# Two-layer trunk with gated FFNs, short convolution and differential attention

A Trainium2 kernel in Tile, and a series of changes to it. Each change is traced through the code, then its result is given.

`trunk` keeps the 512 tokens as four residual tiles `h[t]` of 128 rows. Weights arrive in pairs by DMA, and ScalarE and VectorE split each one into an F32R high part and a low part, so that a projection is three matmuls per block; `Ahead` issues these loads and splits as slots come free. `Later` holds back the transposes that build the next transposed activation, so that they are written between matmuls. PSUM is three `acc` tiles and one `tp` tile of two banks each. Attention runs 32 head-and-block steps as a software pipeline in which scores with softmax, combination, transposes and values belong to different steps, and Tile's dependences and slots order the engines.

## The reference

~~~python
import math
import jax, jax.numpy as jnp
from jax import lax
import numpy as np
D_MODEL = 1024
BATCH = 1
SEQ = 512
DEPTH = 2
N_A_LAYERS = DEPTH // 2
N_B_LAYERS = DEPTH - N_A_LAYERS
HEAD_DIM = 64
N_HEADS = D_MODEL // (2 * HEAD_DIM)
D_FF = 2816
CONV_WIDTH = 3
Q_BLOCK = 128
NORM_EPS = 1e-6
kernel_name = "yoco_shortconv_diffattn_macaron"
def rmsnorm(x, g):
    xf = x.astype(jnp.float32)
    y = xf * lax.rsqrt(jnp.mean(xf * xf, axis=-1, keepdims=True) + NORM_EPS)
    return (y * g.astype(jnp.float32)).astype(x.dtype)
def swiglu(x, w_gu, w_down):
    gate, up = jnp.split(x @ w_gu, 2, axis=-1)
    return (jax.nn.silu(gate) * up) @ w_down
def short_gated_conv(xn, w_in, conv_k, w_out):
    b_gate, c_gate, z = jnp.split(xn @ w_in, 3, axis=-1)
    u = c_gate * z
    rhs = conv_k[:, None, :].astype(u.dtype)
    conv = lax.conv_general_dilated(
        u, rhs, window_strides=(1,), padding=[(CONV_WIDTH - 1, 0)],
        dimension_numbers=('NWC', 'WIO', 'NWC'), feature_group_count=u.shape[-1])
    return (b_gate * conv) @ w_out
def alibi_slopes(n_heads):
    return 2.0 ** (-8.0 * jnp.arange(1, n_heads + 1, dtype=jnp.float32) / n_heads)
def shared_kv(h, kv_norm_g, w_kv):
    Bsz, S, _ = h.shape
    k_flat, v_flat = jnp.split(rmsnorm(h, kv_norm_g) @ w_kv, 2, axis=-1)
    k = k_flat.reshape(Bsz, S, N_HEADS, 2, HEAD_DIM)
    v = v_flat.reshape(Bsz, S, N_HEADS, 2 * HEAD_DIM)
    return k, v
def diff_attention(xn, k, v, w_q, lam_params, subln_g, w_o, lambda_init):
    Bsz, S, _ = xn.shape
    q = (xn @ w_q).reshape(Bsz, S, N_HEADS, 2, HEAD_DIM)
    lp = lam_params.astype(jnp.float32)
    lam = jnp.exp(jnp.sum(lp[0] * lp[1])) - jnp.exp(jnp.sum(lp[2] * lp[3])) + lambda_init
    scale = HEAD_DIM ** -0.5
    n_blocks = S // Q_BLOCK
    q_blocks = q.reshape(Bsz, n_blocks, Q_BLOCK, N_HEADS, 2, HEAD_DIM).swapaxes(0, 1)
    slopes = alibi_slopes(N_HEADS)
    kpos = jnp.arange(S)
    def one_block(args):
        q_blk, start = args
        qpos = start + jnp.arange(Q_BLOCK)
        dist = (qpos[:, None] - kpos[None, :]).astype(jnp.float32)
        s = jnp.einsum('bqhcd,bkhcd->bhcqk', q_blk, k,
                       preferred_element_type=jnp.float32) * scale
        s = s - slopes[None, :, None, None, None] * dist
        s = jnp.where(dist >= 0, s, -jnp.inf)
        p = jax.nn.softmax(s, axis=-1)
        a = p[:, :, 0] - lam * p[:, :, 1]
        return jnp.einsum('bhqk,bkhe->bqhe', a, v)
    o = lax.map(one_block, (q_blocks, jnp.arange(n_blocks) * Q_BLOCK))
    o = o.swapaxes(0, 1).reshape(Bsz, S, N_HEADS, 2 * HEAD_DIM).astype(jnp.float32)
    o = o * lax.rsqrt(jnp.mean(o * o, axis=-1, keepdims=True) + NORM_EPS)
    o = o * subln_g.astype(jnp.float32) * (1.0 - lambda_init)
    return o.reshape(Bsz, S, N_HEADS * 2 * HEAD_DIM).astype(xn.dtype) @ w_o
def setup_inputs(seed: int = 0) -> dict:
    key = jax.random.key(seed)
    ks = jax.random.split(key, 16)
    D = D_MODEL
    nrm = lambda k, shape, fan_in: jax.random.normal(k, shape, jnp.float32) * fan_in ** -0.5
    x = jax.random.normal(ks[0], (BATCH, SEQ, D), jnp.float32)
    ffn_w_gu = nrm(ks[1], (DEPTH, 2, D, 2 * D_FF), D)
    ffn_w_down = nrm(ks[2], (DEPTH, 2, D_FF, D), D_FF)
    norm_g = 1.0 + 0.05 * jax.random.normal(ks[3], (DEPTH, 6, D), jnp.float32)
    conv_w_in = nrm(ks[4], (N_A_LAYERS, D, 3 * D), D)
    conv_k = nrm(ks[5], (N_A_LAYERS, CONV_WIDTH, D), CONV_WIDTH)
    conv_w_out = nrm(ks[6], (N_A_LAYERS, D, D), D)
    kv_norm_g = 1.0 + 0.05 * jax.random.normal(ks[7], (D,), jnp.float32)
    w_kv = nrm(ks[8], (D, 2 * D), D)
    attn_w_q = nrm(ks[9], (N_B_LAYERS, D, D), D)
    attn_lambda = 0.1 * jax.random.normal(ks[10], (N_B_LAYERS, 4, HEAD_DIM), jnp.float32)
    attn_subln_g = 1.0 + 0.05 * jax.random.normal(ks[11], (N_B_LAYERS, 2 * HEAD_DIM), jnp.float32)
    attn_w_o = nrm(ks[12], (N_B_LAYERS, D, D), D)
    return {"x": x, "ffn_w_gu": ffn_w_gu, "ffn_w_down": ffn_w_down, "norm_g": norm_g,
            "conv_w_in": conv_w_in, "conv_k": conv_k, "conv_w_out": conv_w_out,
            "kv_norm_g": kv_norm_g, "w_kv": w_kv, "attn_w_q": attn_w_q,
            "attn_lambda": attn_lambda, "attn_subln_g": attn_subln_g, "attn_w_o": attn_w_o}
def reference(x, ffn_w_gu, ffn_w_down, norm_g, conv_w_in, conv_k, conv_w_out,
              kv_norm_g, w_kv, attn_w_q, attn_lambda, attn_subln_g, attn_w_o):
    h = x
    k = v = None
    for l in range(DEPTH):
        g = norm_g[l]
        if l == N_A_LAYERS:
            k, v = shared_kv(h, kv_norm_g, w_kv)
        h = h + 0.5 * rmsnorm(swiglu(rmsnorm(h, g[0]), ffn_w_gu[l, 0], ffn_w_down[l, 0]), g[1])
        xn = rmsnorm(h, g[2])
        if l < N_A_LAYERS:
            mix = short_gated_conv(xn, conv_w_in[l], conv_k[l], conv_w_out[l])
        else:
            j = l - N_A_LAYERS
            lambda_init = 0.8 - 0.6 * math.exp(-0.3 * l)
            mix = diff_attention(xn, k, v, attn_w_q[j], attn_lambda[j],
                                 attn_subln_g[j], attn_w_o[j], lambda_init)
        h = h + rmsnorm(mix, g[3])
        h = h + 0.5 * rmsnorm(swiglu(rmsnorm(h, g[4]), ffn_w_gu[l, 1], ffn_w_down[l, 1]), g[5])
    return h
_drawn_inputs = setup_inputs
def setup_inputs(seed=0):
    import zlib
    import numpy as np
    out = dict(_drawn_inputs(seed))
    spreads = {}
    factors = {}
    for name, (base, spread) in spreads.items():
        noise = np.random.default_rng([zlib.crc32(name.encode()), seed]).standard_normal(out[name].shape)
        drawn = base * np.exp(spread * noise) if base else spread * noise
        out[name] = __import__('jax').numpy.asarray(drawn.astype(out[name].dtype))
    for name, factor in factors.items():
        out[name] = (out[name] * factor).astype(out[name].dtype)
    return out
~~~

## The kernel

This version passes the check below.

~~~python
import math
from contextlib import ExitStack
import concourse.bass as bass
import concourse.tile as tile
from concourse import mybir
from concourse._compat import with_exitstack
from concourse.masks import make_identity
F32 = mybir.dt.float32
F32R = mybir.dt.float32r
BF16 = mybir.dt.bfloat16
I32 = mybir.dt.int32
AF = mybir.ActivationFunctionType
ALU = mybir.AluOpType
PSUM = bass.MemoryType.PSUM
DRAM = bass.MemoryType.DRAM
P = 128
D = 1024
S = 512
NT = S // P
KT = D // P
NF = 2816 // P
NH = 8
HD = 64
EPS = 1e-6
LAMBDA_INIT = 0.8 - 0.6 * math.exp(-0.3 * 1)
MASKED = 1e36
WBUFS = 7
TAIL = 6
STAG = 3
CHAIN = 8.5
CHAIN_GAP = 5.0
FIRST = slice(0, 256)
SECOND = slice(256, 512)
ALL = slice(0, 512)
class Ahead:
    def __init__(self, make, bufs, count=None):
        self.make, self.bufs, self.count = make, bufs, count
        self.items, self.closed = [], set()
    def pump(self, upto=None):
        while self.count is None or len(self.items) < self.count:
            i = len(self.items)
            if upto is not None and i > upto:
                return
            if i >= self.bufs and (i - self.bufs) not in self.closed:
                return
            self.items.append(self.make(i))
    def get(self, i):
        self.pump(i if i >= len(self.items) else -1)
        return self.items[i]
    def done(self, i):
        self.closed.add(i)
        self.items[i] = None
        self.pump()
class Later:
    def __init__(self):
        self.now, self.queue = 0.0, []
    def tick(self, dt):
        self.now += dt
        while self.queue and self.queue[0][0] <= self.now:
            self.queue.pop(0)[1]()
    def add(self, delay, gap, fn):
        due = self.now + delay
        if self.queue:
            due = max(due, self.queue[-1][0] + gap)
        self.queue.append((due, fn))
    def keep(self, n):
        while len(self.queue) > n:
            self.queue.pop(0)[1]()
@with_exitstack
def trunk(ctx, tc, x, gu, dn, norm_g, cin, ck, cout, kvg, wk, wv, wq, lamp, subg, wo, out):
    nc = tc.nc
    const = ctx.enter_context(tc.tile_pool(name="const", bufs=1))
    hpool = ctx.enter_context(tc.tile_pool(name="hpool", bufs=1))
    xpool = ctx.enter_context(tc.tile_pool(name="xpool", bufs=1))
    wpool = ctx.enter_context(tc.tile_pool(name="wpool", bufs=1))
    work = ctx.enter_context(tc.tile_pool(name="work", bufs=1))
    psum = ctx.enter_context(tc.tile_pool(name="psum", bufs=1, space=PSUM))
    dram = ctx.enter_context(tc.tile_pool(name="dram", bufs=1, space=DRAM))
    later = Later()
    def acc_tile(name):
        return psum.tile([P, 2, 512], F32, tag="acc", bufs=3, name=name)
    def tp_tile(name):
        return psum.tile([P, 2, 512], F32, tag="tp", bufs=1, name=name)
    def col_pairs(ap):
        return [ap[i].rearrange("p u k c -> p u (k c)") for i in range(ap.shape[0])]
    def row_pairs(ap):
        v = ap.rearrange("(n u p) d -> n p u d", u=2, p=P)
        return [v[i] for i in range(v.shape[0])]
    pairs, base = [], {}
    def stream(key, srcs):
        base[key] = 2 * len(pairs)
        pairs.extend(srcs)
    stream("gu00", col_pairs(gu[0, 0]))
    stream("dn00", row_pairs(dn[0, 0]))
    stream("cin", col_pairs(cin))
    stream("cout", row_pairs(cout))
    stream("gu01", col_pairs(gu[0, 1]))
    stream("dn01", row_pairs(dn[0, 1]))
    stream("k", col_pairs(wk))
    stream("v", row_pairs(wv))
    stream("gu10", col_pairs(gu[1, 0]))
    stream("dn10", row_pairs(dn[1, 0]))
    stream("q", col_pairs(wq))
    stream("wo", row_pairs(wo))
    stream("gu11", col_pairs(gu[1, 1]))
    stream("dn11", row_pairs(dn[1, 1]))
    def load_pair(i):
        raw = wpool.tile([P, 2, D], F32, tag="raw", bufs=2, name="raw")
        nc.sync.dma_start(raw, pairs[i])
        return raw
    raws = Ahead(load_pair, 2, len(pairs))
    def split_unit(i):
        raw = raws.get(i // 2)[:, i % 2, :]
        hi = wpool.tile([P, D], F32R, tag="whi", bufs=WBUFS, name="whi")
        lo = wpool.tile([P, D], F32R, tag="wlo", bufs=WBUFS, name="wlo")
        nc.scalar.activation(hi, raw, AF.Copy)
        nc.vector.tensor_tensor(lo, raw, hi.bitcast(F32), ALU.subtract)
        if i % 2:
            raws.done(i // 2)
        return hi, lo
    weights = Ahead(split_unit, WBUFS, 2 * len(pairs))
    def proj(o, key, u, xk, cols, ks=range(KT)):
        hi, lo = weights.get(base[key] + u)
        n = cols.stop - cols.start
        for k in ks:
            c = slice(k * P, (k + 1) * P)
            xh, xl = xk(k)
            for a, b in ((hi, xh), (hi, xl), (lo, xh)):
                nc.tensor.matmul(o[:, cols], a[:, c], b[:, cols],
                                 start=(k == 0 and b is xh and a is hi), stop=(k == KT - 1 and a is lo))
            later.tick(3 * 0.21 * n / 512)
    def close(key, u):
        weights.done(base[key] + u)
    def two_then_two(nf, tail, stag):
        seq = [(f, t) for f in range(nf - tail) for t in range(NT)]
        for g in ((0, 1), (2, 3)):
            seq += [(f, t) for f in range(nf - tail, nf - stag) for t in g]
            for t in g:
                seq += [(f, t) for f in range(nf - stag, nf)] + [(None, t)]
        return seq
    def down(key, seq, parts, finish, tp_token=0, bufs=3):
        first, last, used = {}, {}, {}
        for n, (f, t) in enumerate(seq):
            if f is not None:
                first.setdefault(t, f)
                last[t], used[f] = f, n
        items, item_of, end_of = [], {}, {}
        open_items = {}
        for n, (f, t) in enumerate(seq):
            if f is None:
                continue
            it = open_items.get(f)
            if it is None or (bufs < NH and n - end_of[it] > 8):
                it = open_items[f] = len(items)
                items.append((f, []))
            items[it][1].append(t)
            item_of[n], end_of[it] = it, n
        ring = Ahead(lambda i: parts(items[i][0], items[i][1]), bufs, len(items))
        y = {}
        for n, (f, t) in enumerate(seq):
            if f is None:
                finish(t, y[t])
                continue
            if t not in y:
                if t >= 2:
                    later.keep(0)
                y[t] = tp_tile("y") if t == tp_token else acc_tile("y")
            hi, lo = weights.get(base[key] + f)
            ph, pl = ring.get(item_of[n])(t)
            for a, b in ((ph, hi), (ph, lo), (pl, hi)):
                for c in range(2):
                    nc.tensor.matmul(y[t][:, c, :], a, b[:, c * 512:(c + 1) * 512],
                                     start=(f == first[t] and a is ph and b is hi),
                                     stop=(f == last[t] and a is pl))
            later.tick(6 * 0.216)
            if end_of[item_of[n]] == n:
                ring.done(item_of[n])
            if used[f] == n:
                close(key, f)
    ident = const.tile([P, P], F32, name="ident")
    make_identity(nc, ident)
    mhalf = const.tile([P, 1], F32, name="mhalf")
    nc.gpsimd.memset(mhalf, -0.5)
    lp = const.tile([P, 4, HD], F32, name="lp")
    le = const.tile([P, 2], F32, name="le")
    lj = const.tile([P, HD], F32, name="lj")
    sg = const.tile([P, P], F32, name="sg")
    nlam = const.tile([P, 1], F32, name="nlam")
    dist = const.tile([P, S], F32, name="dist")
    def lambda_constants():
        nc.sync.dma_start(lp, lamp.partition_broadcast(P))
        nc.sync.dma_start(sg, subg.partition_broadcast(P))
        for j in range(2):
            nc.vector.tensor_tensor_reduce(out=lj, in0=lp[:, 2 * j, :], in1=lp[:, 2 * j + 1, :], op0=ALU.mult,
                                           op1=ALU.add, scale=1.0, scalar=0.0, accum_out=le[:, j:j + 1])
        nc.scalar.activation(le, le, AF.Exp)
        nc.vector.tensor_tensor(nlam, le[:, 1:2], le[:, 0:1], ALU.subtract)
        nc.vector.tensor_scalar(nlam, nlam, -LAMBDA_INIT, None, ALU.add)
        nc.vector.tensor_scalar(sg, sg, 1.0 - LAMBDA_INIT, None, ALU.mult)
    def distances():
        dist_i = work.tile([P, S], I32, tag="tmp", bufs=2, name="dist_i")
        nc.gpsimd.iota(dist_i, pattern=[[-1, S]], base=S - P, channel_multiplier=1)
        nc.vector.tensor_copy(dist, dist_i)
        nc.gpsimd.affine_select(out=dist, in_=dist, pattern=[[-1, S]], compare_op=ALU.is_ge, fill=MASKED,
                                base=S - P, channel_multiplier=1)
    h = [hpool.tile([P, D], F32, name=f"h{t}") for t in range(NT)]
    def bcast(row, tag):
        g = work.tile([P, D], F32, tag=tag, bufs=1, name=tag)
        nc.sync.dma_start(g, row.partition_broadcast(P))
        return g
    def rstd(src, n, half=False, scale=1.0):
        junk = work.tile([P, D], BF16, tag="junk", bufs=1, name="junk")
        ss = work.tile([P, 1], F32, tag="ss", bufs=4, name="ss")
        nc.scalar.activation(junk[:, :n], src, AF.Square, scale=scale, accum_out=ss)
        m = 4.0 if half else 1.0
        b = work.tile([P, 1], F32, tag="rb", bufs=4, name="rb")
        nc.gpsimd.tensor_scalar(b, ss, m / n, m * EPS, ALU.mult, ALU.add)
        r = work.tile([P, 1], F32, tag="rs", bufs=4, name="rs")
        nc.gpsimd.tensor_tensor(r, b, mhalf, ALU.pow)
        return r
    def post_norm(t, y, g, half):
        yv = y.rearrange("p a b -> p (a b)")
        r = rstd(yv, D, half)
        tmp = work.tile([P, D], F32, tag="tmp", bufs=2, name="tmp")
        nc.vector.scalar_tensor_tensor(tmp, yv, r, g, ALU.mult, ALU.mult)
        nc.vector.tensor_tensor(h[t], h[t], tmp, ALU.add)
    def new_xT():
        hi = xpool.tile([P, KT, S], F32R, tag="xhi", name="xhi")
        lo = xpool.tile([P, KT, S], F32R, tag="xlo", name="xlo")
        return hi, lo
    def split(hi, lo, src):
        nc.scalar.activation(hi, src, AF.Copy)
        nc.vector.tensor_tensor(lo, src, hi.bitcast(F32), ALU.subtract)
    def to_xT(xT):
        return lambda ps, cols: split(xT[0][:, :, cols], xT[1][:, :, cols], ps)
    def pre_norm(t, targets, delay, ps_tile=tp_tile):
        r = rstd(h[t], D)
        for g, put in targets:
            xn = work.tile([P, D], F32, tag="tmp", bufs=2, name="xn")
            nc.vector.scalar_tensor_tensor(xn, h[t], r, g, ALU.mult, ALU.mult)
            def transposes(xn=xn, put=put):
                ps = ps_tile("xps").rearrange("p a (b c) -> p (a b) c", c=P)
                for k in range(KT):
                    nc.tensor.transpose(ps[:, k, :], xn[:, k * P:(k + 1) * P], ident)
                put(ps, slice(t * P, (t + 1) * P))
            later.add(delay, CHAIN_GAP, transposes)
    def by_halves(jobs, n):
        later.keep(2)
        for j in jobs[:n]:
            j(FIRST)
        later.keep(0)
        for j in jobs[:n]:
            j(SECOND)
        for j in jobs[n:]:
            j(ALL)
    def xk_of(xT):
        return lambda k: (xT[0][:, k, :], xT[1][:, k, :])
    def raw_blocks(pool):
        blocks = {}
        def place(f):
            if f // KT not in blocks:
                blocks[f // KT] = pool.tile([P, KT, S], F32, tag="praw", bufs=3, name="praw")
            return blocks[f // KT][:, f % KT, :]
        return place
    def raw_parts(pool, praws):
        def parts(f, toks):
            a, n = toks[0] * P, len(toks) * P
            ps = pool.tile([P, 2, S], F32R, tag="psp", bufs=3, name="psp")
            split(ps[:, 0, :n], ps[:, 1, :n], praws[f][:, a:a + n])
            def at(t):
                c = slice(t * P - a, (t + 1) * P - a)
                return ps[:, 0, c], ps[:, 1, c]
            return at
        return parts
    def ffn(pool, l, i, xT, finish, halves=3):
        key = f"{l}{i}"
        praws = [None] * NF
        place = raw_blocks(pool)
        tiles = {}
        def job(f):
            def go(cols):
                if f not in tiles:
                    tiles[f] = acc_tile("gu")
                ps = tiles[f]
                for s in range(2):
                    proj(ps[:, s, :], "gu" + key, 2 * f + s, xk_of(xT), cols)
                    if cols.stop == S:
                        close("gu" + key, 2 * f + s)
                if cols.stop == S:
                    sil = pool.tile([P, S], F32, tag="sil", bufs=2, name="sil")
                    nc.scalar.activation(sil, ps[:, 0, :], AF.Silu)
                    praws[f] = place(f)
                    nc.vector.tensor_tensor(praws[f], sil, ps[:, 1, :], ALU.mult)
            return go
        by_halves([job(f) for f in range(NF)], halves)
        g_post = bcast(norm_g[l, 1 if i == 0 else 5], "gpost")
        st = finish()
        down("dn" + key, two_then_two(NF, TAIL, STAG), raw_parts(pool, praws), lambda t, y: st(t, y, g_post, True))
    def conv(pool, xT, finish):
        taps = const.tile([P, KT, 3], F32, name="taps")
        nc.sync.dma_start(taps, ck)
        praws = [None] * KT
        place, place_u = raw_blocks(pool), raw_blocks(pool)
        tiles = {}
        def job_cz(ch):
            def go(cols):
                if ch not in tiles:
                    tiles[ch] = acc_tile("cz")
                ps = tiles[ch]
                for s in range(2):
                    proj(ps[:, s, :], "cin", 3 * ch + s, xk_of(xT), cols)
                    if cols.stop == S:
                        close("cin", 3 * ch + s)
                if cols.stop == S:
                    c = pool.tile([P, S], F32, tag="sil", bufs=2, name="c")
                    nc.scalar.activation(c, ps[:, 0, :], AF.Copy)
                    u = place_u(ch)
                    nc.vector.tensor_tensor(u, c, ps[:, 1, :], ALU.mult)
                    cv = place(ch)
                    nc.vector.tensor_scalar(cv, u, taps[:, ch, 2:3], None, ALU.mult)
                    for sh in (1, 2):
                        nc.vector.scalar_tensor_tensor(cv[:, sh:], u[:, :S - sh], taps[:, ch, 2 - sh:3 - sh],
                                                       cv[:, sh:], ALU.mult, ALU.add)
                    praws[ch] = cv
            return go
        def job_b(ch):
            def go(cols):
                if (ch, "b") not in tiles:
                    tiles[ch, "b"] = acc_tile("b")
                ps = tiles[ch, "b"][:, 0, :]
                proj(ps, "cin", 3 * ch + 2, xk_of(xT), cols)
                if cols.stop == S:
                    close("cin", 3 * ch + 2)
                    nc.vector.tensor_tensor(praws[ch], praws[ch], ps, ALU.mult)
            return go
        jobs = []
        for ch in range(KT):
            jobs += [job_cz(ch), job_b(ch)]
        by_halves(jobs, 3)
        g_post = bcast(norm_g[0, 3], "gpost")
        st = finish()
        down("cout", two_then_two(KT, TAIL, STAG), raw_parts(pool, praws), lambda t, y: st(t, y, g_post, False))
    holder = {}
    def next_xT(row, make=new_xT, tp_token=0):
        def finish():
            g = bcast(row, "gpre")
            holder["xT"] = make()
            targets = [(g, to_xT(holder["xT"]))]
            def go(t, y, g_post, half):
                post_norm(t, y, g_post, half)
                pre_norm(t, targets, CHAIN, acc_tile if t < 2 and tp_token == 3 else tp_tile)
            return go
        return finish
    def store():
        def go(t, y, g_post, half):
            post_norm(t, y, g_post, half)
            nc.sync.dma_start(out[t * P:(t + 1) * P, :], h[t])
        return go
    kscr = dram.tile([NH, P, 2, S], F32, name="kscr")
    vscr = dram.tile([NT, P, D], F32, name="vscr")
    def kv_xT(pool):
        return tuple(pool.tile([P, KT, S], F32R, tag="praw", bufs=3, name="xkv") for _ in range(2))
    def shared_kv(pool, xkv):
        tiles = {}
        def job(hd):
            def go(cols):
                pr = hd // 2
                if pr not in tiles:
                    tiles[pr] = acc_tile("kps")
                ps = tiles[pr][:, hd % 2, :]
                proj(ps, "k", hd, xk_of(xkv), cols)
                if cols.stop == S:
                    close("k", hd)
                    kk = pool.tile([P, 2, S], F32R, tag="psp", bufs=3, name="kk")
                    split(kk[:, 0, :], kk[:, 1, :], ps)
                    nc.gpsimd.dma_start(kscr[hd], kk.bitcast(F32))
            return go
        by_halves([job(hd) for hd in range(6)], 6)
        distances()
        g = bcast(norm_g[1, 0], "gpre")
        holder["xT"] = new_xT()
        for t in range(NT):
            if t % 2 == 0:
                job(6 + t // 2)(ALL)
                later.keep(0)
            pre_norm(t, [(g, to_xT(holder["xT"]))], CHAIN)
        later.keep(0)
        def parts(f, toks):
            def at(t):
                c = slice(t * P, (t + 1) * P)
                return xkv[0][:, f, c], xkv[1][:, f, c]
            return at
        def finish(t, y):
            for n in range(2):
                vs = pool.tile([P, S], F32, tag="sil", bufs=2, name="vs")
                if n == 0:
                    nc.scalar.activation(vs, y[:, n, :], AF.Copy)
                else:
                    nc.vector.tensor_copy(vs, y[:, n, :])
                nc.gpsimd.dma_start(vscr[t][:, n * S:(n + 1) * S], vs)
        down("v", two_then_two(KT, TAIL, STAG), parts, finish)
    def attention(xT, finish):
        with tc.tile_pool(name="att", bufs=1, reuse_waits="tile") as pool:
            tiles, qs, ks, vs = {}, {}, {}, {}
            early = 5
            def q_tile(hd):
                pr = hd // 2 if hd < early else hd
                if hd >= early:
                    return spare
                if pr not in tiles:
                    tiles[pr] = acc_tile("qps")
                return tiles[pr][:, hd % 2 if hd < early else 0, :]
            def q_done(hd):
                close("q", hd)
                ps = q_tile(hd)
                q = pool.tile([P, 2, S], F32R, tag="q", bufs=early, name="q")
                nc.scalar.activation(q[:, 0, :], ps, AF.Copy, scale=-HD ** -0.5)
                nc.vector.scalar_tensor_tensor(q[:, 1, :], ps, -HD ** -0.5, q[:, 0, :].bitcast(F32),
                                               ALU.mult, ALU.subtract)
                qs[hd] = q
            def q_job(hd):
                def go(cols):
                    proj(q_tile(hd), "q", hd, xk_of(xT), cols)
                    if cols.stop == S:
                        q_done(hd)
                return go
            def load_k(hd):
                kt = pool.tile([P, 2, S], F32R, tag="k", bufs=2, name="k")
                nc.sync.dma_start(kt.bitcast(F32), kscr[hd])
                bias = pool.tile([P, S], F32, tag="bias", bufs=2, name="bias")
                nc.gpsimd.tensor_scalar(bias, dist, 2.0 ** -(hd + 1), 0.0, ALU.mult, ALU.add)
                ks[hd] = kt, bias
            def load_v(hd):
                vs[hd] = pool.tile([P, NT, P], F32, tag="v", bufs=2, name="v")
                nc.sync.dma_start(vs[hd], vscr[:, :, hd * P:(hd + 1) * P].rearrange("t p e -> p t e"))
            load_k(0)
            by_halves([q_job(hd) for hd in range(early)], early)
            lambda_constants()
            tp, misc = tp_tile("att_ps"), acc_tile("att_ps2")
            trs, av, spare = (tp[:, 0, :], misc[:, 1, :]), tp[:, 1, :], misc[:, 0, :]
            on, oT = {}, {}
            steps = [(hd, i) for hd in range(NH) for i in range(NT)]
            st = [{} for _ in steps]
            def scores(n):
                hd, i = steps[n]
                kt = ks[hd][0]
                rows, nn = slice(i * P, (i + 1) * P), max((i + 1) * P, 256)
                ps = acc_tile("sc")
                for c in range(2):
                    part = slice(c * HD, (c + 1) * HD)
                    for j, (a, b) in enumerate(((0, 0), (0, 1), (1, 0))):
                        nc.tensor.matmul(ps[:, c, :nn], qs[hd][part, a, rows], kt[part, b, :nn],
                                         start=(j == 0), stop=(j == 2))
                st[n]["ps"] = ps
            def biased(n):
                hd, i = steps[n]
                w = (i + 1) * P
                s = pool.tile([P, 2, S], F32, tag="s", bufs=2, name="s") if n % 2 else \
                    work.tile([P, 2, S], F32, tag="tmp", bufs=2, name="s")
                m = pool.tile([P, 2], F32, tag="m", bufs=4, name="m")
                for c in range(2):
                    nc.vector.tensor_tensor_reduce(out=s[:, c, :w], in0=ks[hd][1][:, S - w:], in1=st[n]["ps"][:, c, :w],
                                                   op0=ALU.add, op1=ALU.min, scale=1.0, scalar=3e38,
                                                   accum_out=m[:, c:c + 1])
                st[n]["s"], st[n]["m"] = s, m
            def exps(n):
                w = (steps[n][1] + 1) * P
                s, m = st[n]["s"], st[n]["m"]
                z = pool.tile([P, 2], F32, tag="z", bufs=4, name="z")
                for c in range(2):
                    nc.scalar.activation(s[:, c, :w], s[:, c, :w], AF.Exp, bias=m[:, c:c + 1], scale=-1.0,
                                         accum_out=z[:, c:c + 1])
                st[n]["z"] = z
            def combined(n):
                w = (steps[n][1] + 1) * P
                s, z = st[n]["s"], st[n]["z"]
                r = pool.tile([P, 2], F32, tag="r", bufs=8, name="r")
                nc.vector.reciprocal(r, z)
                gm = pool.tile([P, 1], F32, tag="gm", bufs=4, name="gm")
                nc.vector.scalar_tensor_tensor(gm, z[:, 0:1], r[:, 1:2], nlam, ALU.mult, ALU.mult)
                a = pool.tile([P, S], F32, tag="a", bufs=4, name="a")
                nc.vector.scalar_tensor_tensor(a[:, :w], s[:, 1, :w], gm, s[:, 0, :w], ALU.mult, ALU.add)
                st[n]["a"], st[n]["r"] = a, r
            def transposed(n):
                w, tr = (steps[n][1] + 1) * P, trs[n % 2]
                for j in range(w // P):
                    c = slice(j * P, (j + 1) * P)
                    nc.tensor.transpose(tr[:, c], st[n]["a"][:, c], ident)
                at = pool.tile([P, S], F32, tag="at", bufs=3, name="at")
                nc.scalar.activation(at[:, :w], tr[:, :w], AF.Copy)
                st[n]["at"] = at
            def values(n):
                hd, i = steps[n]
                o = av[:, i * P:(i + 1) * P]
                for j in range(i + 1):
                    nc.tensor.matmul(o, st[n]["at"][:, j * P:(j + 1) * P], vs[hd][:, j, :],
                                     start=(j == 0), stop=(j == i))
                r0 = st[n]["r"][:, 0:1]
                rr = pool.tile([P, 1], F32, tag="rr", bufs=4, name="rr")
                nc.gpsimd.tensor_tensor(rr, rstd(o, P, scale=r0), r0, ALU.mult)
                st[n]["rs"] = rr
            def normed(n):
                hd, i = steps[n]
                if hd not in on:
                    on[hd] = pool.tile([P, S], F32, tag="on", bufs=3, name="on")
                nc.vector.scalar_tensor_tensor(on[hd][:, i * P:(i + 1) * P], av[:, i * P:(i + 1) * P],
                                               st[n]["rs"], sg, ALU.mult, ALU.mult)
                st[n].clear()
            def o_transposes(hd):
                if "t" not in oT:
                    oT["t"] = new_xT()
                hi, lo = oT["t"]
                for i in range(NT):
                    nc.tensor.transpose(spare[:, i * P:(i + 1) * P], on[hd][:, i * P:(i + 1) * P], ident)
                split(hi[:, hd, :], lo[:, hd, :], spare)
            N = len(steps)
            L_COMB = 1
            OT_AT = (12, 13, 17, 21, 25, 29)
            def iteration(n):
                ok = lambda d: 0 <= n - d < N
                if ok(L_COMB):
                    combined(n - L_COMB)
                if ok(L_COMB + 1):
                    transposed(n - L_COMB - 1)
                if ok(L_COMB + 2):
                    values(n - L_COMB - 2)
                if ok(0):
                    scores(n)
                    biased(n)
                    exps(n)
                if ok(L_COMB + 3):
                    normed(n - L_COMB - 3)
            for n in range(N):
                hd, i = steps[n]
                if i == 0:
                    if hd + 1 < NH:
                        load_k(hd + 1)
                    load_v(hd)
                iteration(n)
                nq = early + hd
                if nq < NH:
                    proj(q_tile(nq), "q", nq, xk_of(xT), ALL, range(2 * i, 2 * i + 2))
                    if i == NT - 1:
                        q_done(nq)
                if n in OT_AT:
                    o_transposes(OT_AT.index(n))
            for n in range(N, N + L_COMB + 4):
                later.add(0.0, 2.6, lambda n=n: iteration(n))
                if n == N:
                    later.add(0.0, 0.0, lambda: o_transposes(NH - 2))
            later.add(0.0, 2.6, lambda: o_transposes(NH - 1))
            g_post = bcast(norm_g[1, 3], "gpost")
            st_next = finish()
            def parts(f, toks):
                def at(t):
                    c = slice(t * P, (t + 1) * P)
                    hi, lo = oT["t"]
                    return hi[:, f, c], lo[:, f, c]
                return at
            seq = [(f, t) for f in range(6) for t in (0, 1)] + [(f, t) for f in (0, 1) for t in (2, 3)]
            for t in (0, 1):
                seq += [(f, t) for f in (6, 7)] + [(None, t)]
            seq += [(f, t) for f in range(2, 6) for t in (2, 3)]
            for t in (2, 3):
                seq += [(f, t) for f in (6, 7)] + [(None, t)]
            down("wo", seq, parts, lambda t, y: st_next(t, y, g_post, False), tp_token=3, bufs=NH)
    for t in range(NT):
        nc.sync.dma_start(h[t], x[t * P:(t + 1) * P, :])
        if t == 1:
            g0 = bcast(norm_g[0, 0], "gpre")
            raws.get(0)
    raws.pump()
    holder["xT"] = new_xT()
    for t in range(NT):
        pre_norm(t, [(g0, to_xT(holder["xT"]))], 0.0)
        later.keep(1)
    weights.pump()
    with tc.tile_pool(name="big0", bufs=1, reuse_waits="tile") as pool:
        ffn(pool, 0, 0, holder["xT"], next_xT(norm_g[0, 2]))
        conv(pool, holder["xT"], next_xT(norm_g[0, 4]))
        ffn(pool, 0, 1, holder["xT"], next_xT(kvg, lambda: kv_xT(pool)))
        shared_kv(pool, holder["xT"])
        ffn(pool, 1, 0, holder["xT"], next_xT(norm_g[1, 2]), halves=0)
    attention(holder["xT"], next_xT(norm_g[1, 4], tp_token=3))
    with tc.tile_pool(name="big1", bufs=1, reuse_waits="tile") as pool:
        ffn(pool, 1, 1, holder["xT"], store)
def _col(w):
    import numpy as np
    n = w.shape[1] // P
    return np.ascontiguousarray(w.reshape(KT, P, n // 2, 2, P).transpose(2, 1, 3, 0, 4))
def kernel(**inputs):
    import numpy as np
    import concourse.bacc as bacc
    from concourse.bass_utils import run_bass_kernel_spmd
    v = {k: np.asarray(a) for k, a in inputs.items()}
    x = np.ascontiguousarray(v["x"].reshape(S, D))
    w = v["ffn_w_gu"]
    F = NF * P
    gu = np.empty((2, 2, NF, P, 2, KT, P), w.dtype)
    for l in range(2):
        for i in range(2):
            for s in range(2):
                part = w[l, i][:, s * F:(s + 1) * F].reshape(KT, P, NF, P)
                gu[l, i, :, :, s] = part.transpose(2, 1, 0, 3)
    ci = v["conv_w_in"][0]
    order = []
    for ch in range(KT):
        order += [D + ch * P, 2 * D + ch * P, ch * P]
    cin = _col(np.concatenate([ci[:, o:o + P] for o in order], axis=1))
    ck = np.ascontiguousarray(v["conv_k"][0].reshape(3, KT, P).transpose(2, 1, 0))
    wkv = v["w_kv"]
    arrays = {
        "x": x,
        "gu": gu,
        "dn": np.ascontiguousarray(v["ffn_w_down"]),
        "norm_g": np.ascontiguousarray(v["norm_g"]),
        "cin": cin,
        "ck": ck,
        "cout": np.ascontiguousarray(v["conv_w_out"][0]),
        "kvg": np.ascontiguousarray(v["kv_norm_g"]),
        "wk": _col(wkv[:, :D]),
        "wv": np.ascontiguousarray(wkv[:, D:]),
        "wq": _col(v["attn_w_q"][0]),
        "lamp": np.ascontiguousarray(v["attn_lambda"][0]),
        "subg": np.ascontiguousarray(v["attn_subln_g"][0]),
        "wo": np.ascontiguousarray(v["attn_w_o"][0]),
    }
    nc = bacc.Bacc("TRN2", target_bir_lowering=False, num_devices=1)
    args = {}
    for name, a in arrays.items():
        args[name] = nc.dram_tensor(name, a.shape, mybir.dt.from_np(a.dtype), kind="ExternalInput").ap()
    out = nc.dram_tensor("out", (S, D), F32, kind="ExternalOutput").ap()
    with tile.TileContext(nc) as tc:
        if True:
            trunk(tc, out=out, **args)
    r = run_bass_kernel_spmd(nc, [arrays], core_ids=[0])
    return r.results[0]["out"].reshape(1, S, D)
~~~

## The check

Each version is built for the chip and then run in the instruction-level simulator with its race detector on. The run must end, and the outputs must be finite and agree with the reference within bounds. A version can fail by a data race (a PSUM bank conflict among them), a semaphore race, a deadlock, NaN or inf, wrong values, a read of memory that it has not written, or a refusal by the build. The simulator fills memory that was never written with NaN and refuses most reads of bytes that still belong to an earlier tile. Tile gives a tile its slot at its first write; tiles of one tag take their slots in the order in which the code first writes them, while other ready work may be reordered; a deadlock over slots is found when the kernel is built.

## Change 1, to the kernel above

~~~diff
--- before.py
+++ after.py
@@ -162,9 +162,11 @@
                 finish(t, y[t])
                 continue
             if t not in y:
-                if t >= 2:
+                if t == tp_token:
                     later.keep(0)
-                y[t] = tp_tile("y") if t == tp_token else acc_tile("y")
+                    y[t] = tp_tile("y")
+                else:
+                    y[t] = acc_tile("y")
             hi, lo = weights.get(base[key] + f)
             ph, pl = ring.get(item_of[n])(t)
             for a, b in ((ph, hi), (ph, lo), (pl, hi)):
@@ -486,7 +488,7 @@
                 for j in range(w // P):
                     c = slice(j * P, (j + 1) * P)
                     nc.tensor.transpose(tr[:, c], st[n]["a"][:, c], ident)
-                at = pool.tile([P, S], F32, tag="at", bufs=3, name="at")
+                at = pool.tile([P, S], F32, tag="at", bufs=2, name="at")
                 nc.scalar.activation(at[:, :w], tr[:, :w], AF.Copy)
                 st[n]["at"] = at
             def values(n):
@@ -495,10 +497,7 @@
                 for j in range(i + 1):
                     nc.tensor.matmul(o, st[n]["at"][:, j * P:(j + 1) * P], vs[hd][:, j, :],
                                      start=(j == 0), stop=(j == i))
-                r0 = st[n]["r"][:, 0:1]
-                rr = pool.tile([P, 1], F32, tag="rr", bufs=4, name="rr")
-                nc.gpsimd.tensor_tensor(rr, rstd(o, P, scale=r0), r0, ALU.mult)
-                st[n]["rs"] = rr
+                st[n]["rs"] = rstd(o, P)
             def normed(n):
                 hd, i = steps[n]
                 if hd not in on:
@@ -573,7 +572,6 @@
     holder["xT"] = new_xT()
     for t in range(NT):
         pre_norm(t, [(g0, to_xT(holder["xT"]))], 0.0)
-        later.keep(1)
     weights.pump()
     with tc.tile_pool(name="big0", bufs=1, reuse_waits="tile") as pool:
         ffn(pool, 0, 0, holder["xT"], next_xT(norm_g[0, 2]))
@@ -631,7 +629,7 @@
         args[name] = nc.dram_tensor(name, a.shape, mybir.dt.from_np(a.dtype), kind="ExternalInput").ap()
     out = nc.dram_tensor("out", (S, D), F32, kind="ExternalOutput").ap()
     with tile.TileContext(nc) as tc:
-        if True:
+        with tc.manual_schedule():
             trunk(tc, out=out, **args)
     r = run_bass_kernel_spmd(nc, [arrays], core_ids=[0])
     return r.results[0]["out"].reshape(1, S, D)
~~~

The change runs the whole `trunk` under `tc.manual_schedule()`, moves the `later` flush in `down` to `tp_token`, drops the prologue's `later.keep(1)`, cuts `at` to two slots and normalises unscaled `o`. Two things are to be checked: whether each `xn` finds a free `tmp` slot in written order while `transposes` are queued, and whether `misc` has its last use before `y[2]` needs an `acc` slot.

Each `pre_norm` writes an `xn` on Vector into tag `tmp`, two slots, and only queues its `transposes`. Without `later.keep(1)` the written order is four such writes, then the splits of `weights.pump()`, then `later.keep(2)` in `by_halves`, which emits the transposes of blocks 0 and 1. Under `tc.manual_schedule()` each engine keeps that order.

PE transposes block 0 into the only `tp` slot, which frees its `xn` for block 2. Block 3's `xn` needs block 1's slot. Block 1's transposes need `tp`. Block 0's `xps` holds `tp` until the subtraction in `split` reads it, and on Vector that subtraction stands behind block 3's write. The circle is closed. The third `raw` waits too, because the subtractions of units 0 and 1 stand behind the same write.

In `down("wo", ...)` twelve steps of 6 * 0.216, 15.6 in all, precede `y[2]`, while the last queued item, `o_transposes(NH - 1)`, is due after 13.0. The last use of `misc` is therefore written first, but the build already stops in the prologue.

Verdict: it deadlocks.

Result: the version deadlocked.

~~~text
DeadlockException: Deadlock detected!
Tile xps_192 (needed by I-193, InstMatmult from kernel.py::246) is waiting for a slot of tag 'tp' of pool 'psum' (bufs=1); all of that tag's slots are held by xps_181.
Tile xn_142 (needed by I-143, InstTensorScalarPtr from kernel.py::242) is waiting for a slot of tag 'tmp' of pool 'work' (bufs=2); all of that tag's slots are held by xn_124, xn_133.
Tile raw_152 (needed by I-153, InstDMACopy from kernel.py::109) is waiting for a slot of tag 'raw' (without tag= or offset=, a tile's tag is its name) of pool 'wpool' (bufs=2); all of that tag's slots are held by raw_100, raw_104.
If the tiles on a line above must be live at the same time, raise bufs= for their tag or give some of them another tag.
  line 631, in kernel: with tile.TileContext(nc) as tc:
~~~

## Change 2, to the kernel above

~~~diff
--- before.py
+++ after.py
@@ -495,10 +495,7 @@
                 for j in range(i + 1):
                     nc.tensor.matmul(o, st[n]["at"][:, j * P:(j + 1) * P], vs[hd][:, j, :],
                                      start=(j == 0), stop=(j == i))
-                r0 = st[n]["r"][:, 0:1]
-                rr = pool.tile([P, 1], F32, tag="rr", bufs=4, name="rr")
-                nc.gpsimd.tensor_tensor(rr, rstd(o, P, scale=r0), r0, ALU.mult)
-                st[n]["rs"] = rr
+                st[n]["rs"] = rstd(o, P)
             def normed(n):
                 hd, i = steps[n]
                 if hd not in on:
~~~

The change drops the scaling by `r0` around the attention sub-norm, so that `values` stores `rstd(o, P)` of the unnormalised `o` directly in `st[n]["rs"]`. Two things are to be checked: whether `EPS` set against the unscaled mean square of `o` gives the reference's norm within bounds, and whether the four-slot `rs` ring keeps each result until `normed` reads it.

`combined` sets `gm` to z0 times 1/z1 times `nlam`, so `a`, and with it `o`, is z0 times the reference's value. Multiplying `o` by `rstd(o, P)` cancels z0 and leaves EPS/z0² where the reference has EPS. `exps` adds the row minimum `m`, so the largest term is 1 and z0 is at least 1; the constant stays between 0 and 1e-6. A row's weights sum to 1 - lambda, near 0.64, over at most 512 keys, so their squares sum to at least 0.41/512, or 8e-4. With rows of `v` near unit mean square, that is the scale of the smallest mean square, and moving 1e-6 beside it shifts the root by less than one part in a thousand.

`iteration(n)` calls `values` for step n-3 and then `normed` for step n-4. Two `rs` results are therefore unread at most, in four slots. The next other user is `post_norm` at `(None, 0)`, written after the last `normed`.

Verdict: it passes the check.

Result: the version passed the check.

## Change 3, to the kernel above

~~~diff
--- before.py
+++ after.py
@@ -425,11 +425,15 @@
                         q_done(hd)
                 return go
             def load_k(hd):
-                kt = pool.tile([P, 2, S], F32R, tag="k", bufs=2, name="k")
-                nc.sync.dma_start(kt.bitcast(F32), kscr[hd])
+                kh = pool.tile([P, 2, S], F32R, tag="kh", bufs=2, name="kh")
+                kl = pool.tile([P, S], F32R, tag="kl", bufs=2, name="kl")
+                for half in range(2):
+                    nc.sync.dma_start(kh[half * HD:(half + 1) * HD].bitcast(F32),
+                                      kscr[hd][:, 0, :].rearrange("(c p) s -> p c s", p=HD))
+                nc.sync.dma_start(kl.bitcast(F32), kscr[hd][:, 1, :])
                 bias = pool.tile([P, S], F32, tag="bias", bufs=2, name="bias")
                 nc.gpsimd.tensor_scalar(bias, dist, 2.0 ** -(hd + 1), 0.0, ALU.mult, ALU.add)
-                ks[hd] = kt, bias
+                ks[hd] = kh, kl, bias
             def load_v(hd):
                 vs[hd] = pool.tile([P, NT, P], F32, tag="v", bufs=2, name="v")
                 nc.sync.dma_start(vs[hd], vscr[:, :, hd * P:(hd + 1) * P].rearrange("t p e -> p t e"))
~~~

The change makes `load_k` load a doubled high part `kh` and a separate low part `kl` in place of `kt`, and stores `kh, kl, bias` in `ks[hd]`. Two things are to be checked: whether `scores` and `biased` index `ks[hd]` to the operands they need, and whether the `att` pool with `kh` and `kl` fits in SBUF beside the other pools.

`scores` still takes `kt = ks[hd][0]`, which is now `kh`. Its two planes hold the high parts of components 0 and 1, where those of `kt` held the high and the low parts of both, so `kt[part, b, :nn]` mixes the components. `biased` still takes `ks[hd][1]`, which is now `kl`, so distance and mask are lost. Both are faults of value, which the build does not look for; pool sizes are settled earlier, when the kernel is built.

The wide rings of `att`, in KiB per partition, are `q` 20, `kh` 8, `kl` 4, `bias` 4, `v` 4, `s` 8, `a` 8, `at` 6 and `on` 6, together 68. Beside them stand `hpool` 16, `xpool` 32, `wpool` 72, `work` 18.4 and `const` 4.4, together 142.8. The Trainium skill's page "SBUF — State Buffer" gives about 208 KiB usable per partition, which leaves 65.2. The wide rings alone exceed that, before `m`, `z`, `r`, `gm` and `rr` are counted, so the pool `att` cannot be placed.

Verdict: the build refuses it.

Result: the version was refused by the build.

~~~text
ValueError: Not enough space for pool "att" with 68.75 kb per partition, max_allocated=0 in MemoryType.SB. There was 65.03125 kb per partition left
  Pool allocated at kernel.py:403
  line 639, in kernel: trunk(tc, out=out, **args)
~~~

## Change 4, to the kernel above

~~~diff
--- before.py
+++ after.py
@@ -224,10 +224,10 @@
         tmp = work.tile([P, D], F32, tag="tmp", bufs=2, name="tmp")
         nc.vector.scalar_tensor_tensor(tmp, yv, r, g, ALU.mult, ALU.mult)
         nc.vector.tensor_tensor(h[t], h[t], tmp, ALU.add)
+    x_hi = xpool.tile([P, KT, S], F32R, name="x_hi")
+    x_lo = xpool.tile([P, KT, S], F32R, name="x_lo")
     def new_xT():
-        hi = xpool.tile([P, KT, S], F32R, tag="xhi", name="xhi")
-        lo = xpool.tile([P, KT, S], F32R, tag="xlo", name="xlo")
-        return hi, lo
+        return x_hi, x_lo
     def split(hi, lo, src):
         nc.scalar.activation(hi, src, AF.Copy)
         nc.vector.tensor_tensor(lo, src, hi.bitcast(F32), ALU.subtract)
@@ -414,9 +414,11 @@
                 close("q", hd)
                 ps = q_tile(hd)
                 q = pool.tile([P, 2, S], F32R, tag="q", bufs=early, name="q")
-                nc.scalar.activation(q[:, 0, :], ps, AF.Copy, scale=-HD ** -0.5)
-                nc.vector.scalar_tensor_tensor(q[:, 1, :], ps, -HD ** -0.5, q[:, 0, :].bitcast(F32),
-                                               ALU.mult, ALU.subtract)
+                for c in range(2):
+                    own, other = slice(c * HD, (c + 1) * HD), slice((1 - c) * HD, (2 - c) * HD)
+                    nc.scalar.activation(q[own, c, :], ps[own], AF.Copy, scale=-HD ** -0.5)
+                    nc.vector.scalar_tensor_tensor(q[other, c, :], ps[own], -HD ** -0.5, q[own, c, :].bitcast(F32),
+                                                   ALU.mult, ALU.subtract)
                 qs[hd] = q
             def q_job(hd):
                 def go(cols):
@@ -425,11 +427,15 @@
                         q_done(hd)
                 return go
             def load_k(hd):
-                kt = pool.tile([P, 2, S], F32R, tag="k", bufs=2, name="k")
-                nc.sync.dma_start(kt.bitcast(F32), kscr[hd])
+                kh = pool.tile([P, 2, S], F32R, tag="kh", bufs=2, name="kh")
+                kl = pool.tile([P, S], F32R, tag="kl", bufs=2, name="kl")
+                for half in range(2):
+                    nc.sync.dma_start(kh[half * HD:(half + 1) * HD].bitcast(F32),
+                                      kscr[hd][:, 0, :].rearrange("(c p) s -> p c s", p=HD))
+                nc.sync.dma_start(kl.bitcast(F32), kscr[hd][:, 1, :])
                 bias = pool.tile([P, S], F32, tag="bias", bufs=2, name="bias")
                 nc.gpsimd.tensor_scalar(bias, dist, 2.0 ** -(hd + 1), 0.0, ALU.mult, ALU.add)
-                ks[hd] = kt, bias
+                ks[hd] = kh, kl, bias
             def load_v(hd):
                 vs[hd] = pool.tile([P, NT, P], F32, tag="v", bufs=2, name="v")
                 nc.sync.dma_start(vs[hd], vscr[:, :, hd * P:(hd + 1) * P].rearrange("t p e -> p t e"))
@@ -443,14 +449,13 @@
             st = [{} for _ in steps]
             def scores(n):
                 hd, i = steps[n]
-                kt = ks[hd][0]
+                kh, kl, _ = ks[hd]
                 rows, nn = slice(i * P, (i + 1) * P), max((i + 1) * P, 256)
                 ps = acc_tile("sc")
                 for c in range(2):
-                    part = slice(c * HD, (c + 1) * HD)
-                    for j, (a, b) in enumerate(((0, 0), (0, 1), (1, 0))):
-                        nc.tensor.matmul(ps[:, c, :nn], qs[hd][part, a, rows], kt[part, b, :nn],
-                                         start=(j == 0), stop=(j == 2))
+                    own = slice(c * HD, (c + 1) * HD)
+                    nc.tensor.matmul(ps[:, c, :nn], qs[hd][:, c, rows], kh[:, c, :nn], start=True, stop=False)
+                    nc.tensor.matmul(ps[:, c, :nn], qs[hd][own, c, rows], kl[own, :nn], start=False, stop=True)
                 st[n]["ps"] = ps
             def biased(n):
                 hd, i = steps[n]
@@ -459,7 +464,7 @@
                     work.tile([P, 2, S], F32, tag="tmp", bufs=2, name="s")
                 m = pool.tile([P, 2], F32, tag="m", bufs=4, name="m")
                 for c in range(2):
-                    nc.vector.tensor_tensor_reduce(out=s[:, c, :w], in0=ks[hd][1][:, S - w:], in1=st[n]["ps"][:, c, :w],
+                    nc.vector.tensor_tensor_reduce(out=s[:, c, :w], in0=ks[hd][2][:, S - w:], in1=st[n]["ps"][:, c, :w],
                                                    op0=ALU.add, op1=ALU.min, scale=1.0, scalar=3e38,
                                                    accum_out=m[:, c:c + 1])
                 st[n]["s"], st[n]["m"] = s, m
@@ -478,7 +483,7 @@
                 nc.vector.reciprocal(r, z)
                 gm = pool.tile([P, 1], F32, tag="gm", bufs=4, name="gm")
                 nc.vector.scalar_tensor_tensor(gm, z[:, 0:1], r[:, 1:2], nlam, ALU.mult, ALU.mult)
-                a = pool.tile([P, S], F32, tag="a", bufs=4, name="a")
+                a = pool.tile([P, S], F32, tag="a", bufs=3, name="a")
                 nc.vector.scalar_tensor_tensor(a[:, :w], s[:, 1, :w], gm, s[:, 0, :w], ALU.mult, ALU.add)
                 st[n]["a"], st[n]["r"] = a, r
             def transposed(n):
@@ -486,7 +491,7 @@
                 for j in range(w // P):
                     c = slice(j * P, (j + 1) * P)
                     nc.tensor.transpose(tr[:, c], st[n]["a"][:, c], ident)
-                at = pool.tile([P, S], F32, tag="at", bufs=3, name="at")
+                at = pool.tile([P, S], F32, tag="at", bufs=2, name="at")
                 nc.scalar.activation(at[:, :w], tr[:, :w], AF.Copy)
                 st[n]["at"] = at
             def values(n):
@@ -571,10 +576,16 @@
             raws.get(0)
     raws.pump()
     holder["xT"] = new_xT()
-    for t in range(NT):
-        pre_norm(t, [(g0, to_xT(holder["xT"]))], 0.0)
+    first = [(g0, to_xT(holder["xT"]))]
+    with tc.manual_schedule():
+        for t in (0, 1):
+            pre_norm(t, first, 0.0, acc_tile if t else tp_tile)
         later.keep(1)
-    weights.pump()
+        weights.pump(0)
+        later.keep(0)
+        weights.pump(1)
+    for t in (2, 3):
+        pre_norm(t, first, 4.0)
     with tc.tile_pool(name="big0", bufs=1, reuse_waits="tile") as pool:
         ffn(pool, 0, 0, holder["xT"], next_xT(norm_g[0, 2]))
         conv(pool, holder["xT"], next_xT(norm_g[0, 4]))
~~~

The change repacks `q` and the keys so that each component's score takes two matmuls, shares `x_hi` and `x_lo` for every `new_xT()`, trims the `a` and `at` rings and reorders the prologue. Two things are to be checked: whether `q[:, c]` against `kh[:, c]`, plus the `kl` product, gives all three split terms, and whether writes to `x_hi` and `x_lo` follow every read of the older values.

`q_done` puts component `c`'s high part on partitions `own` of `q[:, c, :]` and its low part on `other`; `load_k` puts the key's high part on both halves of `kh[:, c]`. The 128-row matmul sums high by high over `own` and low by high over `other`. The 64-row matmul, with `start=False`, adds high by low from `kl[own]`. `biased` takes `ks[hd][2]`, the bias. `kh` and `kl` add 4 KiB, one 2 KiB slot less in each of `a` and `at` returns it, and either ring has two live tiles at most.

The jobs of `ffn` and `conv` read the pair before the `transposes` that refill it are written. The last query projection is at step 11, the first `o_transposes` at step 12. In `down("wo", ...)` block `t` reads only its own 128 columns, and `pre_norm(t)` refills them after its last `(f, t)`. Each write thus follows its readers. In the prologue, blocks 0 and 1 are written before `FIRST` and the others before `SECOND`; Vector's order there, two `xn` writes and then four subtractions, puts no instruction ahead of one it needs.

Verdict: it passes the check.

Result: the version passed the check.

## Change 5, to the kernel above

~~~diff
--- before.py
+++ after.py
@@ -224,10 +224,10 @@
         tmp = work.tile([P, D], F32, tag="tmp", bufs=2, name="tmp")
         nc.vector.scalar_tensor_tensor(tmp, yv, r, g, ALU.mult, ALU.mult)
         nc.vector.tensor_tensor(h[t], h[t], tmp, ALU.add)
+    x_hi = xpool.tile([P, KT, S], F32R, name="x_hi")
+    x_lo = xpool.tile([P, KT, S], F32R, name="x_lo")
     def new_xT():
-        hi = xpool.tile([P, KT, S], F32R, tag="xhi", name="xhi")
-        lo = xpool.tile([P, KT, S], F32R, tag="xlo", name="xlo")
-        return hi, lo
+        return x_hi, x_lo
     def split(hi, lo, src):
         nc.scalar.activation(hi, src, AF.Copy)
         nc.vector.tensor_tensor(lo, src, hi.bitcast(F32), ALU.subtract)
@@ -404,12 +404,11 @@
             tiles, qs, ks, vs = {}, {}, {}, {}
             early = 5
             def q_tile(hd):
-                pr = hd // 2 if hd < early else hd
                 if hd >= early:
                     return spare
-                if pr not in tiles:
-                    tiles[pr] = acc_tile("qps")
-                return tiles[pr][:, hd % 2 if hd < early else 0, :]
+                if hd // 2 not in tiles:
+                    tiles[hd // 2] = acc_tile("qps")
+                return tiles[hd // 2][:, hd % 2, :]
             def q_done(hd):
                 close("q", hd)
                 ps = q_tile(hd)
@@ -571,10 +570,16 @@
             raws.get(0)
     raws.pump()
     holder["xT"] = new_xT()
-    for t in range(NT):
-        pre_norm(t, [(g0, to_xT(holder["xT"]))], 0.0)
+    first = [(g0, to_xT(holder["xT"]))]
+    with tc.manual_schedule():
+        for t in (0, 1):
+            pre_norm(t, first, 0.0, acc_tile if t else tp_tile)
         later.keep(1)
-    weights.pump()
+        weights.pump(0)
+        later.keep(0)
+        weights.pump(1)
+    for t in (2, 3):
+        pre_norm(t, first, 4.0)
     with tc.tile_pool(name="big0", bufs=1, reuse_waits="tile") as pool:
         ffn(pool, 0, 0, holder["xT"], next_xT(norm_g[0, 2]))
         conv(pool, holder["xT"], next_xT(norm_g[0, 4]))
~~~

The change replaces the tagged xT tiles with one fixed pair, `x_hi` and `x_lo`, simplifies `q_tile`, and puts the first two `pre_norm` calls and weight splits under `tc.manual_schedule()`. Two things are to be checked: whether `o_transposes` and later `pre_norm` writes touch only columns whose earlier readers precede them, and whether the prologue's written order lets every `tmp`, `tp` and `acc` slot come free.

Heads 5 to 7 project from `xT` during steps 0 to 11, and `OT_AT` begins at 12, so the first `o_transposes` is written after the last of those reads. `down("wo", ...)` reads `hi[:, f, c]` with `c` the 128 columns of block `t`. `pre_norm(t)` is called at `(None, t)`, after all eight `f` of that block, and its `put` writes only those columns. The jobs of `ffn` and `conv` are all written before `finish()`. Tile orders each later write behind these reads.

In the prologue the `xn` of blocks 0 and 1 take the two `tmp` slots. `later.keep(1)` writes block 0's transposes into `tp`, and `later.keep(0)` block 1's into an `acc` slot. Vector's order is two `xn` writes, then the subtractions of block 0, unit 0, block 1 and unit 1; none stands ahead of something it needs. Blocks 2 and 3 then reuse `tmp` slots whose readers are already written, `tp` serves their transposes in turn, and the three `gu` tiles find `acc` drained.

Verdict: it passes the check.

Result: the version passed the check.

## Change 6, on top of change 4

~~~diff
--- before.py
+++ after.py
@@ -483,7 +483,7 @@
                 nc.vector.reciprocal(r, z)
                 gm = pool.tile([P, 1], F32, tag="gm", bufs=4, name="gm")
                 nc.vector.scalar_tensor_tensor(gm, z[:, 0:1], r[:, 1:2], nlam, ALU.mult, ALU.mult)
-                a = pool.tile([P, S], F32, tag="a", bufs=3, name="a")
+                a = pool.tile([P, S], F32, tag="a", bufs=4, name="a")
                 nc.vector.scalar_tensor_tensor(a[:, :w], s[:, 1, :w], gm, s[:, 0, :w], ALU.mult, ALU.add)
                 st[n]["a"], st[n]["r"] = a, r
             def transposed(n):
~~~

The change raises the `a` ring in `combined` from three slots to four, leaving the `kh`, `kl` and `at` tiles as they are. Two things are to be checked: whether the `att` pool with the added slot fits in a partition of SBUF beside `const`, `hpool`, `xpool`, `wpool` and `work`, and whether `transposed` reads each `a` before its slot is written again.

`att` holds these wide rings, in KiB per partition: `q` five slots of 4, `kh` two of 4, `kl` two of 2, `bias` two of 2, `v` two of 2, `s` two of 4, `a` now four of 2, `at` two of 2 and `on` three of 2. They sum to 66. The pools open at the same time are `const` 4.4, `hpool` 16, `xpool` 32 for `x_hi` and `x_lo`, `wpool` 16 for `raw` plus 56 for `whi` and `wlo`, and `work` 18.4, together 142.8. From the 208 KiB or so that the Trainium skill's page "SBUF — State Buffer" leaves usable, 65.2 remain. The wide rings exceed it by themselves, and 24 small slots of 32 bytes come on top, so `att` finds no room and the build stops there.

The order of uses has no fault: `iteration(n)` writes `combined` for step n-1 and then `transposed` for step n-2. Two `a` tiles are live at most, which three or four slots both cover.

Verdict: the build refuses it.

Result: the version was refused by the build.

~~~text
ValueError: Not enough space for pool "att" with 66.75 kb per partition, max_allocated=0 in MemoryType.SB. There was 65.03125 kb per partition left
  Pool allocated at kernel.py:403
  line 646, in kernel: trunk(tc, out=out, **args)
~~~

## Change 7, to the kernel above

~~~diff
--- before.py
+++ after.py
@@ -571,10 +571,16 @@
             raws.get(0)
     raws.pump()
     holder["xT"] = new_xT()
-    for t in range(NT):
-        pre_norm(t, [(g0, to_xT(holder["xT"]))], 0.0)
+    first = [(g0, to_xT(holder["xT"]))]
+    with tc.manual_schedule():
+        for t in (0, 1):
+            pre_norm(t, first, 0.0, acc_tile if t else tp_tile)
         later.keep(1)
-    weights.pump()
+        weights.pump(0)
+        later.keep(0)
+        weights.pump(1)
+    for t in (2, 3):
+        pre_norm(t, first, 4.0)
     with tc.tile_pool(name="big0", bufs=1, reuse_waits="tile") as pool:
         ffn(pool, 0, 0, holder["xT"], next_xT(norm_g[0, 2]))
         conv(pool, holder["xT"], next_xT(norm_g[0, 4]))
~~~

The change places the first two token blocks' `pre_norm` and the first two weight splits under `tc.manual_schedule()`, gives token block 1 an `acc` tile, and queues blocks 2 and 3 with a delay. Two things are to be checked: whether the written order frees each `tmp`, `tp` and `acc` slot before its next user, and whether `by_halves` runs every queued `transposes` before a `proj` reads those columns.

The `xn` of blocks 0 and 1 take the two `tmp` slots. `later.keep(1)` writes block 0's transposes into `tp` together with their split, `weights.pump(0)` splits unit 0, `later.keep(0)` writes block 1's transposes into an `acc` tile with their split, and `weights.pump(1)` splits unit 1. Vector's written order is two `xn` writes and then four subtractions, each of which needs only earlier work. The `xn` of blocks 2 and 3 follow the transposes that free both `tmp` slots. `tp` passes from block 0 to 2 to 3, and the three `gu` tiles are written after block 1's split, the last reader of its `acc` tile.

Blocks 0 and 1 fill columns 0 to 255, which is all that the `FIRST` jobs read. Blocks 2 and 3 are queued, due at 4.0 and 9.0, while the three `FIRST` jobs tick 3 * 2 * 8 * 0.315, or 15.1. In any case `later.keep(0)` stands before `SECOND`. Meanwhile units 0 to 5 stay open, six of the seven weight slots.

Verdict: it passes the check.

Result: the version passed the check.

## Change 8, to the kernel above

~~~diff
--- before.py
+++ after.py
@@ -414,9 +414,11 @@
                 close("q", hd)
                 ps = q_tile(hd)
                 q = pool.tile([P, 2, S], F32R, tag="q", bufs=early, name="q")
-                nc.scalar.activation(q[:, 0, :], ps, AF.Copy, scale=-HD ** -0.5)
-                nc.vector.scalar_tensor_tensor(q[:, 1, :], ps, -HD ** -0.5, q[:, 0, :].bitcast(F32),
-                                               ALU.mult, ALU.subtract)
+                for c in range(2):
+                    own, other = slice(c * HD, (c + 1) * HD), slice((1 - c) * HD, (2 - c) * HD)
+                    nc.scalar.activation(q[own, c, :], ps[own], AF.Copy, scale=-HD ** -0.5)
+                    nc.vector.scalar_tensor_tensor(q[other, c, :], ps[own], -HD ** -0.5, q[own, c, :].bitcast(F32),
+                                                   ALU.mult, ALU.subtract)
                 qs[hd] = q
             def q_job(hd):
                 def go(cols):
~~~

The change makes `q_done` write each component's high part to its own partitions of `q[:, c, :]` and its low part to the other component's partitions. Two things are to be checked: whether the products of `qs[hd][part, a, rows]` and `kt[part, b, :nn]` in `scores` sum to component `c`'s score within bounds, and whether the subtraction may read partitions `own` and write partitions `other`.

Plane 0 of `q` now holds component 0's high part on partitions 0 to 63 and its low part on 64 to 127; plane 1 holds component 1's low part on 0 to 63 and its high part on 64 to 127. All four quarters are written. For `c` = 0, `scores` sums high0 by khigh0, high0 by klow0 and low1 by khigh0. For `c` = 1 it sums low0 by khigh1, low0 by klow1 and high1 by khigh1. Each component keeps its high by high product, and only products with a residual are misplaced or missing. Even a high part rounded to eight significant bits leaves residuals of at most 1/256 of a value, so scores of unit spread move by thousandths, which stays within bounds.

The subtraction reads `ps[own]` in PSUM and `q[own, c, :]` in SBUF and writes `q[other, c, :]`. The Trainium skill's page "SBUF — State Buffer" gives each operand its own start address and the instruction one channel count, here 64, so the output may start on other partitions. One input is in PSUM, as allowed.

Verdict: it passes the check.

Result: the version passed the check.
